# A change to a kernel

A Trainium2 kernel in Tile. Each change is traced through the code before it is run; then its result is given, and at the end why.

## The inputs

From the reference program:

~~~python
D_MODEL = 1024
BATCH = 1
SEQ = 512
DEPTH = 2
N_META = 16
CHUNK = 64
N_PAD = CHUNK - N_META
GDN_HEADS = D_MODEL // 128
GDN_DK = 128
GDN_DV = 128
GDN_QK = GDN_HEADS * GDN_DK
GDN_V = GDN_HEADS * GDN_DV
CONV_K = 5
CONV_DIM = 2 * GDN_QK + GDN_V
RET_HEADS = D_MODEL // 256
RET_DK = 256
RET_DV = 512
RET_QK = RET_HEADS * RET_DK
RET_V = RET_HEADS * RET_DV
ROPE_BASE = 10000.0
FFN_HIDDEN = -(-8 * D_MODEL // (3 * 256)) * 256
SPLIT_SIZES = (CONV_DIM, GDN_V, 2 * GDN_HEADS, 2 * GDN_HEADS, RET_QK, RET_QK, RET_V, RET_V, D_MODEL, D_MODEL)
N_IN = CONV_DIM + GDN_V + 4 * GDN_HEADS + 2 * RET_QK + 2 * RET_V + 2 * D_MODEL
EPS = 1e-6
kernel_name = "hybrid_gdn_retention_encoder"
_drawn_inputs = setup_inputs
def setup_inputs(seed: int = 0) -> dict:
    key = jax.random.key(seed)
    ks = jax.random.split(key, 20)
    f32 = jnp.float32
    def dense(k, shape, fan_in):
        return jax.random.normal(k, shape, f32) * (fan_in ** -0.5)
    def gain(k, shape):
        return 1.0 + 0.02 * jax.random.normal(k, shape, f32)
    x = jax.random.normal(ks[0], (BATCH, SEQ, D_MODEL), f32)
    meta_tokens = jax.random.normal(ks[1], (N_META, D_MODEL), f32)
    norm_mix = gain(ks[2], (DEPTH, D_MODEL))
    w_in = dense(ks[3], (DEPTH, D_MODEL, N_IN), D_MODEL)
    conv_w = dense(ks[4], (DEPTH, CONV_K, CONV_DIM), CONV_K)
    gdn_a_log = jnp.log(jax.random.uniform(ks[5], (DEPTH, 2, GDN_HEADS), f32, 1.0, 16.0))
    dt = jnp.exp(jax.random.uniform(ks[6], (DEPTH, 2, GDN_HEADS), f32, math.log(1e-3), math.log(1e-1)))
    gdn_dt_bias = dt + jnp.log(-jnp.expm1(-dt))
    gdn_norm = gain(ks[7], (DEPTH, GDN_DV))
    base_logit = jnp.log(2.0 ** (5.0 + jnp.arange(RET_HEADS, dtype=f32)) - 1.0)
    ret_decay_logit = base_logit + 0.1 * jax.random.normal(ks[8], (DEPTH, 2, RET_HEADS), f32)
    w_up_a = dense(ks[9], (DEPTH, GDN_V, D_MODEL), GDN_V)
    w_up_b = dense(ks[10], (DEPTH, RET_V, D_MODEL), RET_V)
    w_out = dense(ks[11], (DEPTH, D_MODEL, D_MODEL), D_MODEL)
    norm_ffn = gain(ks[12], (DEPTH, D_MODEL))
    w_ffn_in = dense(ks[13], (DEPTH, D_MODEL, 2 * FFN_HIDDEN), D_MODEL)
    w_ffn_out = dense(ks[14], (DEPTH, FFN_HIDDEN, D_MODEL), FFN_HIDDEN)
    norm_final = gain(ks[15], (D_MODEL,))
    return {"x": x, "meta_tokens": meta_tokens, "norm_mix": norm_mix, "w_in": w_in, "conv_w": conv_w,
            "gdn_a_log": gdn_a_log, "gdn_dt_bias": gdn_dt_bias, "gdn_norm": gdn_norm,
            "ret_decay_logit": ret_decay_logit, "w_up_a": w_up_a, "w_up_b": w_up_b, "w_out": w_out,
            "norm_ffn": norm_ffn, "w_ffn_in": w_ffn_in, "w_ffn_out": w_ffn_out, "norm_final": norm_final}
def setup_inputs(seed=0):
    import zlib
    import numpy as np
    out = dict(_drawn_inputs(seed))
    spreads = {}
    factors = {'gdn_norm': 5.774, 'norm_ffn': 2.815, 'norm_final': 2.862}
    for name, (base, spread) in spreads.items():
        noise = np.random.default_rng([zlib.crc32(name.encode()), seed]).standard_normal(out[name].shape)
        drawn = base * np.exp(spread * noise) if base else spread * noise
        out[name] = __import__('jax').numpy.asarray(drawn.astype(out[name].dtype))
    for name, factor in factors.items():
        out[name] = (out[name] * factor).astype(out[name].dtype)
    return out
~~~

## The kernel

This version passes the check below.

~~~python
from contextlib import ExitStack
import numpy as np
import concourse.bass as bass
import concourse.tile as tile
from concourse import mybir
from concourse._compat import with_exitstack
F32 = mybir.dt.float32
F32R = mybir.dt.float32r
AF = mybir.ActivationFunctionType
ALU = mybir.AluOpType
AX = mybir.AxisListType
PSUM = bass.MemoryType.PSUM
DRAM = bass.MemoryType.DRAM
P = 128
D = 1024
KT = D // P
NM = 16
SEQ = 512
L = NM + SEQ
NC = 4
NCH = NC + 1
DEPTH = 2
H = 8
RH = 4
DV = 512
FFN = 2816
FT = FFN // P
EPS = 1e-6
SW = L + 400
NA = 80.0
NB = 100.0
NL = 75.0
GF = 2
VERB = False
DC = 'sync'
DS = 'sync'
DL = 'gpsimd'
UB = 5
TB = 4
TCKW = dict(schedule_with_timeline_sim=True)
PRI = 300
WB = (2, 3)
C_Z, C_AB, C_QB, C_KB, C_VB, C_GB, C_GA, C_GT = 3072, 4096, 4128, 5152, 6176, 8224, 10272, 11296
def host_constants():
    j = np.arange(P)[:, None]
    i = np.arange(P)[None, :]
    f = np.float32
    big = f(-30000.0)
    blk = j // 32
    half = 64
    inv = 10000.0 ** (-np.arange(P, dtype=np.float64) / P)
    ang = inv[:, None] * np.arange(L, dtype=np.float64)[None, :]
    rel = (np.arange(SW)[None, :] - 400) - j
    cols = {
        "ident": np.eye(P),
        "ones": np.ones((P, P)),
        "triF": (j <= i) * 1.0,
        "triB": (j >= i) * 1.0,
        "maskF": np.where(i >= j, 0.0, big),
        "maskB": np.where(i <= j, 0.0, big),
        "lvF": ((j // half == i // half) & (blk % 2 == 1) & ((i // 32) % 2 == 0)) * 1.0,
        "lvB": ((j // half == i // half) & (blk % 2 == 0) & ((i // 32) % 2 == 1)) * 1.0,
        "bm": (blk == np.arange(4)[None, :]) * 1.0,
        "cos": np.cos(ang),
        "sin": np.sin(ang),
        "rel": rel,
    }
    off, n = {}, 0
    for k, v in cols.items():
        off[k] = (n, v.shape[1])
        n += v.shape[1]
    a = np.concatenate([np.asarray(v, f) for v in cols.values()], axis=1)
    return np.ascontiguousarray(a), off
CONST, COFF = host_constants()
def bc(ap, shape):
    return ap.to_broadcast(shape)
@with_exitstack
def trunk(ctx: ExitStack, tc: tile.TileContext, x, meta, norm_mix, w_in, conv_w, a_log, dt_bias, gdn_norm,
          ret_logit, w_up_a, w_up_b, w_out, norm_ffn, w_ffn_in, w_ffn_out, norm_final, constd, out):
    nc = tc.nc
    cp = ctx.enter_context(tc.tile_pool(name="cp", bufs=1))
    dp = ctx.enter_context(tc.tile_pool(name="dp", bufs=1, space=DRAM))
    wp = ctx.enter_context(tc.tile_pool(name="wp", bufs=2))
    xp = ctx.enter_context(tc.tile_pool(name="xp", bufs=1))
    tp = ctx.enter_context(tc.tile_pool(name="tp", bufs=TB))
    pmm = ctx.enter_context(tc.tile_pool(name="pmm", bufs=2, space=PSUM))
    pmx = ctx.enter_context(tc.tile_pool(name="pmx", bufs=2, space=PSUM))
    pmc = ctx.enter_context(tc.tile_pool(name="pmc", bufs=4, space=PSUM))
    def mm(o, l, r, start=True, stop=True):
        nc.tensor.matmul(o, lhsT=l, rhs=r, start=start, stop=stop)
    def stt(o, a, s, b, op0, op1, eng=None):
        (eng or nc.vector).scalar_tensor_tensor(out=o, in0=a, scalar=s, in1=b, op0=op0, op1=op1)
    def tt(o, a, b, op, eng=None):
        (eng or nc.vector).tensor_tensor(out=o, in0=a, in1=b, op=op)
    def ts(o, a, s, op, eng=None, s2=None, op2=None):
        kw = {} if op2 is None else {"op1": op2}
        (eng or nc.vector).tensor_scalar(out=o, in0=a, scalar1=s, scalar2=s2, op0=op, **kw)
    def act(o, a, f, **kw):
        nc.scalar.activation(o, a, f, **kw)
    def tmp(name="t"):
        return tp.tile([P, L + 4], F32, name=name, tag="t")
    def ctmp(name="u"):
        return tp.tile([P, L + 4], F32, name=name, tag="u", bufs=UB)
    def pt(name="px"):
        return pmx.tile([P, 512], F32, name=name, tag="mx")
    def ct(name="pc"):
        return pmc.tile([P, 512], F32, name=name, tag="mc")
    MUL, ADD, SUB, MIN = ALU.mult, ALU.add, ALU.subtract, ALU.min
    cst = {}
    for k in ("ident", "ones", "triF", "triB", "maskF", "maskB", "lvF", "lvB", "bm", "cos", "sin"):
        o, n = COFF[k]
        cst[k] = cp.tile([P, n], F32, name="c_" + k)
        nc.sync.dma_start(cst[k], constd[:, o:o + n])
    ident, ones = cst["ident"], cst["ones"]
    biasc = cp.tile([P, 4], F32, name="biasc")
    nc.vector.memset(biasc[:, 0:1], EPS)
    nc.vector.memset(biasc[:, 1:2], 4 * 256 * EPS)
    nc.vector.memset(biasc[:, 2:3], 4 * 128 * EPS * 4 * EPS)
    cw = cp.tile([P, DEPTH, 120], F32, name="cw")
    for l in range(DEPTH):
        raw = tp.tile([120, P], F32, name="cwr", tag="t")
        nc.sync.dma_start(raw, conv_w[l].rearrange("t (i p) -> (t i) p", p=P))
        ps = pt()
        nc.tensor.transpose(ps[:, :120], raw, ident[:120, :120])
        nc.vector.tensor_copy(cw[:, l, :], ps[:, :120])
    gain = cp.tile([P, 42], F32, name="gain")
    raw = tp.tile([42, P], F32, name="gr", tag="t")
    nc.sync.dma_start(raw[0:16, :], norm_mix.rearrange("l (i p) -> (l i) p", p=P))
    nc.sync.dma_start(raw[16:32, :], norm_ffn.rearrange("l (i p) -> (l i) p", p=P))
    nc.sync.dma_start(raw[32:40, :], norm_final.rearrange("(i p) -> i p", p=P))
    nc.sync.dma_start(raw[40:42, :], gdn_norm)
    ps = pt()
    nc.tensor.transpose(ps[:, :42], raw, ident[:42, :42])
    nc.vector.tensor_copy(gain, ps[:, :42])
    prm = cp.tile([P, 80], F32, name="prm")
    nc.sync.dma_start(prm[:, 0:32], a_log.rearrange("l d h -> (l d h)").partition_broadcast(P))
    nc.sync.dma_start(prm[:, 32:64], dt_bias.rearrange("l d h -> (l d h)").partition_broadcast(P))
    nc.sync.dma_start(prm[:, 64:80], ret_logit.rearrange("l d h -> (l d h)").partition_broadcast(P))
    def softplus(o, z, n):
        t = [tp.tile([P, 80], F32, name=f"sp{q}", tag="u", bufs=UB)[:, :n] for q in range(4)]
        y, s, s2, q = t
        act(y, z, AF.Abs)
        act(y, y, AF.Exp, scale=-1.0)
        ts(s, y, 2.0, ADD)
        nc.vector.reciprocal(s, s)
        tt(s, s, y, MUL)
        tt(s2, s, s, MUL)
        ts(q, s2, 1.0 / 15.0, MUL)
        for k in (13, 11, 9, 7, 5, 3):
            stt(q, q, 1.0 / k, s2, ADD, MUL)
        stt(q, q, 1.0, s, ADD, MUL)
        ts(s, z, 0.0, ALU.max)
        stt(o, q, 2.0, s, MUL, ADD)
    nea = cp.tile([P, 32], F32, name="nea")
    act(nea, prm[:, 0:32], AF.Exp)
    ts(nea, nea, -1.0, MUL)
    lg = cp.tile([P, 16], F32, name="lg")
    ts(lg, prm[:, 64:80], -1.0, MUL)
    softplus(lg, lg, 16)
    lgn = cp.tile([P, 16], F32, name="lgn")
    nc.vector.tensor_copy(lgn, lg)
    ts(lg, lg, -1.0, MUL)
    hd = dp.tile([KT, P, L], F32, name="hd")
    def split(hi, lo, src):
        nc.scalar.copy(hi, src)
        tt(lo, src, hi.bitcast(F32), SUB)
    def weights(src, c0, kt=8):
        with tc.high_priority(offset=PRI):
            raw = wp.tile([P, 8, P], F32, name="wraw", tag="wraw", bufs=WB[0])
            nc.sync.dma_start(raw[:, :kt], src[:, c0:c0 + P].rearrange("(k p) c -> p k c", p=P))
            hi = wp.tile([P, 8, P], F32R, name="whi", tag="whi", bufs=WB[1])
            lo = wp.tile([P, 8, P], F32R, name="wlo", tag="wlo", bufs=WB[1])
            split(hi[:, :kt], lo[:, :kt], raw[:, :kt])
        return hi, lo
    def mm3(ps, w, xh, xl, kt, n0, n, first=True, last=True, k0=0):
        hi, lo = w
        for k in range(kt):
            a, b = xh(k0 + k)[:, n0:n0 + n], xl(k0 + k)[:, n0:n0 + n]
            mm(ps[:, :n], hi[:, k, :], a, start=first and k == 0, stop=False)
            mm(ps[:, :n], hi[:, k, :], b, start=False, stop=False)
            mm(ps[:, :n], lo[:, k, :], a, start=False, stop=last and k == kt - 1)
    FULL = [(0, 264), (264, 264)]
    TAIL = [(NM, 512)]
    def rsqrt(dst, src, scale, bias):
        act(dst, src, AF.Ln, scale=scale, bias=bias)
        act(dst, dst, AF.Exp, scale=-0.5)
    def norm(hs, g0, halves):
        t0 = halves[0][0]
        accs = tmp("nacc")
        for i in range(KT):
            sq = accs if i == 0 else tmp("nsq")
            act(sq[:, t0:L], hs[i][:, t0:L], AF.Square)
            if i:
                tt(accs[:, t0:L], accs[:, t0:L], sq[:, t0:L], ADD)
        rs = tmp("nrs")
        for n0, n in halves:
            ps = pt("nps")
            mm(ps[:, :n], ones, accs[:, n0:n0 + n])
            rsqrt(rs[:, n0:n0 + n], ps[:, :n], 1.0 / D, biasc[:, 0:1])
        xh, xl = [], []
        for i in range(KT):
            xn = tmp("nxn")
            stt(xn[:, t0:L], hs[i][:, t0:L], gain[:, g0 + i:g0 + i + 1], rs[:, t0:L], MUL, MUL)
            a = xp.tile([P, L], F32R, name="xh", tag="xh", bufs=8)
            b = xp.tile([P, L], F32R, name="xl", tag="xl", bufs=8)
            split(a[:, t0:L], b[:, t0:L], xn[:, t0:L])
            xh.append(a)
            xl.append(b)
        return xh, xl
    with tc.tile_pool(name="ip", bufs=1) as ip:
        xt = ip.tile([P, NC, D], F32, name="xt")
        nc.sync.dma_start(xt, x[0].rearrange("(c p) d -> p c d", p=P))
        mt = ip.tile([NM, D], F32, name="mt")
        nc.sync.dma_start(mt, meta)
        hs = []
        for i in range(KT):
            h = ip.tile([P, L], F32, name="h0", tag="h0", bufs=8)
            ps = pt()
            for c in range(NC):
                nc.tensor.transpose(ps[:, c * P:(c + 1) * P], xt[:, c, i * P:(i + 1) * P], ident)
            nc.vector.tensor_copy(h[:, NM:L], ps)
            ps = pt()
            nc.tensor.transpose(ps[:, 0:NM], mt[:, i * P:(i + 1) * P], ident[:NM, :NM])
            nc.scalar.copy(h[:, 0:NM], ps[:, 0:NM])
            nc.sync.dma_start(hd[i], h)
            hs.append(h)
        xn = norm(hs, 0, FULL)
    for l in range(DEPTH):
        xn = layer(tc, nc, locals(), l, xn)
def layer(tc, nc, env, l, xn):
    (x, cp, dp, wp, xp, tp, mm, stt, tt, ts, act, tmp, ctmp, pt, ct, pmm, cst, ident, ones, biasc, cw, gain, prm, softplus,
     nea, lg, lgn, hd, split, weights, mm3, FULL, TAIL, rsqrt, norm, constd, out, w_in, w_up_a, w_up_b, w_out,
     w_ffn_in, w_ffn_out, MUL, ADD, SUB, MIN) = (env[k] for k in (
        "x", "cp", "dp", "wp", "xp", "tp", "mm", "stt", "tt", "ts", "act", "tmp", "ctmp", "pt", "ct", "pmm", "cst", "ident", "ones",
        "biasc", "cw", "gain", "prm", "softplus", "nea", "lg", "lgn", "hd", "split", "weights", "mm3", "FULL", "TAIL",
        "rsqrt", "norm", "constd", "out", "w_in", "w_up_a", "w_up_b", "w_out", "w_ffn_in", "w_ffn_out",
        "MUL", "ADD", "SUB", "MIN"))
    last = l == DEPTH - 1
    tail = TAIL if last else FULL
    t0 = NM if last else 0
    W = w_in[l]
    def acc(tiles):
        return lambda k: tiles[k]
    def project(src, c0, nt, xs, halves, consume, kts=(8,)):
        xh, xl = xs
        for t in range(nt):
            pss = [pmm.tile([P, 512], F32, name="mmps", tag="mm") for _ in halves]
            k0 = 0
            for j, kt in enumerate(kts):
                w = weights(src[k0 * P:(k0 + kt) * P], c0 + t * P, kt)
                for (n0, n), ps in zip(halves, pss):
                    mm3(ps, w, acc(xh), acc(xl), kt, n0, n, first=j == 0, last=j == len(kts) - 1, k0=k0)
                k0 += kt
            for (n0, n), ps in zip(halves, pss):
                consume(t, n0, n, ps[:, :n])
    od_a = dp.tile([H, P, L], F32, name="od_a", tag="od_a", bufs=2)
    od_b = dp.tile([16, P, L], F32, name="od_b", tag="od_b", bufs=2)
    zd = dp.tile([H, P, L], F32, name="zd", tag="zd", bufs=2)
    gd = dp.tile([16, P, L], F32, name="gd", tag="gd", bufs=2)
    msd = dp.tile([12, L], F32, name="msd", tag="msd", bufs=2)
    rsd = dp.tile([12, L], F32, name="rsd", tag="rsd", bufs=2)
    mixctx = ExitStack()
    sp = mixctx.enter_context(tc.tile_pool(name=f"sp{l}", bufs=1))
    gp = mixctx.enter_context(tc.tile_pool(name=f"gp{l}", bufs=2))
    rp = mixctx.enter_context(tc.tile_pool(name=f"rp{l}", bufs=1))
    g = sp.tile([P, 80], F32, name="g")
    beta = sp.tile([P, 2, NCH, H], F32, name="beta")
    gc = sp.tile([P, 2, NCH, H], F32, name="gc")
    gt = sp.tile([P, 2, NCH, H], F32, name="gt")
    negc = sp.tile([P, 2, NCH, H], F32, name="negc")
    sS = sp.tile([P, 2, NCH, H], F32, name="sS")
    eS = sp.tile([P, 2, NCH, H], F32, name="eS")
    grow = dp.tile([16, L], F32, name="grow", tag="grow", bufs=2)
    def scalars():
        ab = ctmp("ab")
        def consume(t, n0, n, ps):
            nc.vector.tensor_copy(ab[0:32, n0:n0 + n], ps[0:32])
        project(W, C_AB, 1, xn, FULL, consume)
        ps = ct("abt")
        for c in range(NC):
            nc.tensor.transpose(ps[:, c * 32:(c + 1) * 32], ab[0:32, NM + c * P:NM + (c + 1) * P], ident[:32, :32])
        nc.tensor.transpose(ps[0:NM, P:P + 32], ab[0:32, 0:NM], ident[:32, :32])
        abt = tp.tile([P, NCH, 2, 16], F32, name="abt", tag="t")
        nc.vector.memset(abt[:, NC], 0.0)
        nc.vector.tensor_copy(abt[:, 0:NC].rearrange("p c s h -> p (c s h)"), ps[:, 0:P])
        nc.vector.tensor_copy(abt[0:NM, NC].rearrange("p s h -> p (s h)"), ps[0:NM, P:P + 32])
        z = tp.tile([P, 80], F32, name="zz", tag="t")
        tt(z.rearrange("p (c h) -> p c h", c=NCH), abt[:, :, 0, :],
           bc(prm[:, 32 + 16 * l:48 + 16 * l].unsqueeze(1), [P, NCH, 16]), ADD)
        softplus(g, z, 80)
        g3 = g.rearrange("p (c h) -> p c h", c=NCH)
        tt(g3, g3, bc(nea[:, 16 * l:16 * l + 16].unsqueeze(1), [P, NCH, 16]), MUL)
        bsrc = abt[:, :, 1, :].rearrange("p c (d h) -> p d c h", d=2)
        for d in range(2):
            act(beta[:, d], bsrc[:, d], AF.Tanh, scale=0.5)
        ts(beta, beta, 0.5, MUL, s2=0.5, op2=ADD)
        g4 = g.rearrange("p (c d h) -> p d c h", c=NCH, d=2)
        ps = ct("gcps")
        tri = (cst["triF"], cst["triB"])
        for d in range(2):
            mm(ps[:, d * 32:(d + 1) * 32], tri[d], g4[:, d, 0:NC])
            mm(ps[:, 64 + d * 40:64 + d * 40 + 32], ones, g4[:, d, 0:NC])
            mm(ps[:, 64 + d * 40 + 32:64 + d * 40 + 40], ones[0:NM, :], g4[0:NM, d, NC])
            mm(ps[0:NM, 144 + d * 8:152 + d * 8], tri[d][0:NM, 0:NM], g4[0:NM, d, NC])
        nc.vector.memset(gc[:, :, NC], 0.0)
        nc.vector.tensor_copy(gc[:, :, 0:NC], ps[:, 0:64].rearrange("p (d c h) -> p d c h", d=2, c=NC))
        nc.vector.tensor_copy(gc[0:NM, :, NC], ps[0:NM, 144:160].rearrange("p (d h) -> p d h", d=2))
        nc.vector.tensor_copy(gt.rearrange("p d c h -> p (d c h)"), ps[:, 64:144])
        act(negc, gc, AF.Exp)
        ts(negc, negc, -1.0, MUL)
        tt(sS, gt, gc, SUB)
        act(sS, sS, AF.Exp)
        act(eS, gt, AF.Exp)
        for d in range(2):
            ps = ct("grps")
            nc.tensor.transpose(ps[0:32, 0:P], gc[:, d, 0:NC], ident)
            nc.tensor.transpose(ps[0:8, P:P + NM], gc[0:NM, d, NC], ident[:NM, :NM])
            gr = tp.tile([32, P + NM], F32, name="gr", tag="u", bufs=UB)
            nc.vector.tensor_copy(gr[:, 0:P], ps[0:32, 0:P])
            nc.vector.tensor_copy(gr[0:8, P:], ps[0:8, P:P + NM])
            for c in range(NC):
                getattr(nc, DC).dma_start(grow[d * 8:d * 8 + 8, NM + c * P:NM + (c + 1) * P], gr[c * 8:c * 8 + 8, 0:P])
            getattr(nc, DC).dma_start(grow[d * 8:d * 8 + 8, 0:NM], gr[0:8, P:])
    def tok(c):
        return (NM + c * P, P) if c < NC else (0, NM)
    def gdn_front(h, st):
        hh = h % 2
        qk = gp.tile([P, 2, L], F32, name="qk", tag="qk", bufs=2)
        v2 = ctmp("v2")
        for s in range(3):
            xc = ctmp("xc")
            nc.gpsimd.memset(xc[:, 0:2], 0.0)
            nc.gpsimd.memset(xc[:, L + 2:L + 4], 0.0)
            def consume(t, n0, n, ps):
                nc.scalar.copy(xc[:, 2 + n0:2 + n0 + n], ps)
            yield from units(W, s * 1024 + h * P, 1, xn, FULL, consume)
            ac = ctmp("ac")
            i = s * 8 + h
            ts(ac[:, :L], xc[:, 0:L], cw[:, l, i:i + 1], MUL)
            for t in range(1, 5):
                stt(ac[:, :L], xc[:, t:t + L], cw[:, l, t * 24 + i:t * 24 + i + 1], ac[:, :L], MUL, ADD)
            th = xc[:, :L]
            act(th, ac[:, :L], AF.Tanh, scale=0.5)
            stt(qk[:, s] if s < 2 else v2[:, :L], th, 1.0, ac[:, :L], ADD, MUL)
        q, k = qk[:, 0], qk[:, 1]
        ktok = gp.tile([P, NCH, P], F32, name="ktok", tag="ktok", bufs=2)
        vtok = gp.tile([P, NCH, P], F32, name="vtok", tag="vtok", bufs=2)
        pm = ct("kvm")
        for s, (src, dst) in enumerate(((k, ktok), (v2, vtok))):
            ps = ct("kvt")
            for c in range(NC):
                n0, n = tok(c)
                nc.tensor.transpose(ps[:, c * P:(c + 1) * P], src[:, n0:n0 + n], ident)
            nc.tensor.transpose(pm[0:NM, s * P:(s + 1) * P], src[:, 0:NM], ident)
            nc.scalar.copy(dst[:, 0:NC].rearrange("p c d -> p (c d)"), ps)
        nc.vector.tensor_copy(ktok[0:NM, NC], pm[0:NM, 0:P])
        nc.vector.tensor_copy(vtok[0:NM, NC], pm[0:NM, P:2 * P])
        ssk = st["ssk"]
        sq = ctmp("ksq")
        tt(sq[:, 0:512], ktok[:, 0:NC].rearrange("p c d -> p (c d)"), ktok[:, 0:NC].rearrange("p c d -> p (c d)"), MUL)
        nc.vector.tensor_reduce(out=ssk[:, hh, 0:NC], in_=sq[:, 0:512].rearrange("p (c d) -> p c d", c=NC), op=ADD, axis=AX.X)
        tt(sq[0:NM, 0:P], ktok[0:NM, NC], ktok[0:NM, NC], MUL)
        nc.vector.tensor_reduce(out=ssk[0:NM, hh, NC:NCH], in_=sq[0:NM, 0:P], op=ADD, axis=AX.X)
        st[h] = dict(q=q, k=k, ktok=ktok, vtok=vtok)
    def gdn_products(h, st):
        s = st[h]
        hh = h % 2
        q, k = s["q"], s["k"]
        kk, kq, km = ct("kk"), ct("kq"), ct("km")
        for c in range(NCH):
            n0, n = tok(c)
            a = kk[:, c * P:(c + 1) * P] if c < NC else km[0:NM, 0:NM]
            b = kq[:, c * P:(c + 1) * P] if c < NC else km[0:NM, NM:2 * NM]
            mm(a, k[:, n0:n0 + n], k[:, n0:n0 + n])
            mm(b, k[:, n0:n0 + n], q[:, n0:n0 + n])
        yield 0.4
        s["gr"], s["N"], s["P"], s["Pm"] = [], [], [], []
        cn = st["cn"]
        for d in range(2):
            gr = gp.tile([P, L], F32, name="gcr", tag="gcr", bufs=4)
            getattr(nc, DC).dma_start(gr, grow[d * 8 + h:d * 8 + h + 1, :].partition_broadcast(P))
            dd = tp.tile([P, NC, P], F32, name="dd", tag="u", bufs=UB)
            dm = gp.tile([NM, NM], F32, name="dm", tag="dm", bufs=2)
            mk = cst["maskF"] if d == 0 else cst["maskB"]
            for c in range(NCH):
                n0, n = tok(c)
                o = dd[:, c] if c < NC else dm
                stt(o, gr[0:n, n0:n0 + n], gc[0:n, d, c, h:h + 1], mk[0:n, 0:n], SUB, MIN)
            act(dd, dd, AF.Exp)
            act(dm, dm, AF.Exp)
            yield 1.6
            N = gp.tile([P, NC, P], F32, name="N", tag="NQ", bufs=8)
            Nm = gp.tile([32, 32], F32, name="Nm", tag="Nm", bufs=4)
            nc.vector.memset(Nm, 0.0)
            Pt = gp.tile([P, NC, P], F32, name="P", tag="P", bufs=4)
            Pm = gp.tile([NM, NM], F32, name="Pm", tag="Pm", bufs=6)
            for c in range(NC):
                stt(N[:, c], kk[:, c * P:(c + 1) * P], cn[:, d, c, hh:hh + 1], dd[:, c], MUL, MUL)
            stt(Nm[0:NM, 0:NM], km[0:NM, 0:NM], cn[0:NM, d, NC, hh:hh + 1], dm, MUL, MUL)
            yield 1.3
            j = hh * 2 + d
            src, srcm = N, Nm
            if d == 1:
                src = tp.tile([P, NC, P], F32, name="NT", tag="u", bufs=UB)
                nc.vector.transpose(src.rearrange("p c d -> p (c d)"), N.rearrange("p c d -> p (c d)"))
                srcm = gp.tile([32, 32], F32, name="NmT", tag="NmT", bufs=2)
                nc.vector.transpose(srcm, Nm)
            nd = dp.tile([P, NC, P], F32, name="nd", tag="nd", bufs=8)
            getattr(nc, DC).dma_start(nd, src)
            w0 = st["w0"]
            for c in range(NC):
                base = nd[:, c, :]
                blocks = bass.AP(base.tensor, base.offset, [[32 * NC * P + 32, 4], [NC * P, 32], [1, 32]])
                getattr(nc, DC).dma_start(w0[j * 16 + c * 4:j * 16 + c * 4 + 4, :].rearrange("b (r i) -> b r i", r=32), blocks)
            ndm = dp.tile([32, 32], F32, name="ndm", tag="ndm", bufs=8)
            getattr(nc, DC).dma_start(ndm, srcm)
            getattr(nc, DC).dma_start(w0[64 + j:65 + j, :], ndm.rearrange("r i -> (r i)").unsqueeze(0))
            tt(Pt.rearrange("p c d -> p (c d)"), kq, dd.rearrange("p c d -> p (c d)"), MUL)
            tt(Pm, km[0:NM, NM:2 * NM], dm, MUL)
            s["gr"].append(gr)
            s["N"].append(N)
            s["P"].append(Pt)
            s["Pm"].append(Pm)
            yield 1.2
    def gdn_decayed(h, st):
        s = st[h]
        for d in range(2):
            gr = s["gr"][d]
            act(gr, gr, AF.Exp)
            tt(gr, gr, s["q"], MUL)
        for c in range(NCH):
            n = tok(c)[1]
            vt = s["vtok"][0:n, c]
            ts(vt, vt, st["nk"][0:n, c, h % 2:h % 2 + 1], MUL)
        yield 2.2
    def gdn_solve(st):
        w0 = st["w0"]
        w3 = w0.rearrange("p (r i) -> p r i", r=32)
        nc.gpsimd.memset(w0[:, 0:1024:33], 1.0)
        for q in range(30, 0, -1):
            n = 31 - q
            t = gp.tile([68, 256], F32, name="st", tag="st", bufs=2)[:, :q * n].rearrange("p (j i) -> p j i", j=q)
            tt(t, bc(w3[:, 0:q, q:q + 1], [68, q, n]), bc(w3[:, q:q + 1, q + 1:32], [68, q, n]), MUL)
            tt(w3[:, 0:q, q + 1:32], w3[:, 0:q, q + 1:32], t, ADD)
            if q % 2:
                yield 1.05
        xd = dp.tile([68, 1024], F32, name="xd", tag="xd", bufs=2)
        getattr(nc, DC).dma_start(xd, w0)
        st["xd"] = xd
        yield 4.0
    def gdn_levels(h, d, st):
        s = st[h]
        j = (h % 2) * 2 + d
        xd = st["xd"]
        N = s["N"][d]
        qc = gp.tile([P, NC, 32], F32, name="qc", tag="qc", bufs=4)
        base = xd[j * 16:j * 16 + 16, :]
        getattr(nc, DC).dma_start(qc, bass.AP(base.tensor, base.offset, [[32, P], [4096, NC], [1, 32]]))
        A = gp.tile([P, NC, P], F32, name="QT", tag="NQ", bufs=8)
        B = gp.tile([P, NC, P], F32, name="QT2", tag="NQ", bufs=8)
        for c in range(NC):
            tt(A[:, c].rearrange("p (b i) -> p b i", b=4), bc(qc[:, c].unsqueeze(1), [P, 4, 32]),
               bc(cst["bm"].unsqueeze(2), [P, 4, 32]), MUL)
        ps = ct("tq")
        for c in range(NC):
            nc.tensor.transpose(ps[:, c * P:(c + 1) * P], A[:, c], ident)
        nc.scalar.copy(B.rearrange("p c d -> p (c d)"), ps)
        yield 1.0
        Q, T = (A, B) if d == 0 else (B, A)
        fl = lambda a: a.rearrange("p c d -> p (c d)")
        lv = cst["lvF"] if d == 0 else cst["lvB"]
        ps = ct("lvy")
        for c in range(NC):
            mm(ps[:, c * P:(c + 1) * P], N[:, c], T[:, c])
        Y = tp.tile([P, NC, P], F32, name="Y", tag="u", bufs=UB)
        tt(Y, ps.rearrange("p (c d) -> p c d", c=NC), bc(lv.unsqueeze(1), [P, NC, P]), MUL)
        yield 0.8
        lo, hi = slice(0, 64), slice(64, 128)
        a, b = (lo, hi) if d == 0 else (hi, lo)
        p1, p2 = ct("lvt"), ct("lvq")
        for c in range(NC):
            mm(p1[a, c * 64:(c + 1) * 64], Q[a, c, a], Y[a, c, a])
            mm(p2[:, c * P:(c + 1) * P], Y[:, c], Q[:, c])
        tt(T[a, :, a], T[a, :, a], p1[a, 0:256].rearrange("p (c d) -> p c d", c=NC), ADD)
        tt(fl(Q), fl(Q), p2, ADD)
        yield 1.3
        ps = ct("l64")
        for c in range(NC):
            mm(ps[b, c * 64:(c + 1) * 64], N[a, c, b], T[a, c, a])
        Y2 = gp.tile([P, NC, 64], F32, name="Y2", tag="Y2", bufs=2)
        nc.scalar.copy(Y2[b], ps[b, 0:256].rearrange("p (c d) -> p c d", c=NC))
        yield 0.7
        ps = ct("l64b")
        for c in range(NC):
            mm(ps[a, c * 64:(c + 1) * 64], Y2[b, c], Q[b, c, b])
        nc.vector.tensor_copy(Q[a, :, b], ps[a, 0:256].rearrange("p (c d) -> p c d", c=NC))
        Qm = gp.tile([NM, NM], F32, name="Qm", tag="Qm", bufs=6)
        mb = xd[64 + j:65 + j, :]
        if d == 0:
            getattr(nc, DC).dma_start(Qm, bass.AP(mb.tensor, mb.offset, [[32, NM], [1, NM]]))
        else:
            with nc.allow_non_contiguous_dma(reason="16 x 16 block, transposed"):
                getattr(nc, DC).dma_start(Qm, bass.AP(mb.tensor, mb.offset, [[1, NM], [32, NM]]))
        s["Q%d" % d], s["Qm%d" % d] = Q, Qm
        yield 0.7
    ORDER = ([NC, 0, 1, 2, 3], [3, 2, 1, 0, NC])
    def gdn_scan(hs, st):
        S = {}
        begun = set()
        for step in range(NCH):
            combos = []
            for h in hs:
                for d in range(2):
                    c = ORDER[d][step]
                    dead = last and c == NC
                    end = step == NCH - 1
                    if not (end and dead):
                        combos.append((h, d, c, dead, end) + tok(c))
            rs, xs = {}, {}
            for h, d, c, dead, end, n0, n in combos:
                s = st[h]
                if (h, d) not in S:
                    rs[h, d] = s["vtok"][0:n, c]
                    continue
                ps = ct("ks")
                mm(ps[0:n, 0:P], s["k"][:, n0:n0 + n], S[h, d])
                r = gp.tile([P, P], F32, name="r", tag="r", bufs=4)[0:n]
                stt(r, ps[0:n, 0:P], negc[0:n, d, c, h:h + 1], s["vtok"][0:n, c], MUL, ADD)
                rs[h, d] = r
                yield 0.35
            for h, d, c, dead, end, n0, n in combos:
                s, hh = st[h], h % 2
                ps = ct("yy")
                Q = s["Q%d" % d][:, c] if c < NC else s["Qm%d" % d]
                mm(ps[0:n, 0:P], Q, rs[h, d])
                xx = gp.tile([P, 2, P], F32, name="xx", tag="xx", bufs=4)
                if not end:
                    act(xx[0:n, 1], ps[0:n, 0:P], AF.Copy, scale=st["cs"][0:n, d, c, hh:hh + 1])
                if not dead:
                    ts(xx[0:n, 0], ps[0:n, 0:P], st["cc"][0:n, d, c, hh:hh + 1], MUL)
                xs[h, d] = xx
                yield 0.5
            for h, d, c, dead, end, n0, n in combos:
                s, xx, prev = st[h], xs[h, d], S.get((h, d))
                if not end:
                    p2 = ct("sn")
                    mm(p2[:, 0:P], s["ktok"][0:n, c], xx[0:n, 1])
                    S2 = gp.tile([P, P], F32, name="S", tag="S", bufs=8)
                    if prev is None:
                        nc.vector.tensor_copy(S2, p2[:, 0:P])
                    else:
                        stt(S2, prev, eS[:, d, c, h:h + 1], p2[:, 0:P], MUL, ADD)
                    S[h, d] = S2
                if not dead:
                    po = ct("oo")
                    Pt = s["P"][d][:, c] if c < NC else s["Pm"][d]
                    if prev is not None:
                        mm(po[:, 0:n], prev, s["gr"][d][:, n0:n0 + n], stop=False)
                    mm(po[:, 0:n], xx[0:n, 0], Pt, start=prev is None)
                    o = s["o"][:, n0:n0 + n]
                    if (h, c) in begun:
                        tt(o, o, po[:, 0:n], ADD)
                    else:
                        nc.scalar.copy(o, po[:, 0:n])
                        begun.add((h, c))
                yield 0.6
    def mean_square(row, sq, scale, bias):
        ms = ctmp("ms")[0:1]
        for n0, n in tail:
            ps = ct("oms")
            mm(ps[0:1, :n], ones[:, 0:1], sq[:, n0:n0 + n])
            ts(ms[:, n0:n0 + n], ps[0:1, :n], scale, MUL, s2=bias, op2=ADD)
        getattr(nc, DS).dma_start(msd[row:row + 1, t0:L], ms[:, t0:L])
    def gdn_out(h, st):
        s = st[h]
        o, q = s["o"], s["q"]
        getattr(nc, DS).dma_start(od_a[h, :, t0:L], o[:, t0:L])
        sq, q2 = ctmp("osq"), ctmp("q2")
        act(sq[:, t0:L], o[:, t0:L], AF.Square)
        act(q2[:, t0:L], q[:, t0:L], AF.Square)
        stt(sq[:, t0:L], q2[:, t0:L], 128.0 * 128.0 * EPS, sq[:, t0:L], MUL, ADD)
        yield 1.0
        mean_square(h, sq, 4.0 / 128.0, 4 * 128 * EPS * 4 * EPS)
        yield 1.0
    def gated(dst):
        def consume(t, n0, n, ps):
            th = tp.tile([P, 512], F32, name="gth", tag="th", bufs=2)
            act(th[:, :n], ps, AF.Tanh, scale=0.5)
            stt(dst[:, n0:n0 + n], th[:, :n], 1.0, ps, ADD, MUL)
        return consume
    def gdn_begin(gi, st):
        hs = (2 * gi, 2 * gi + 1)
        st["ssk"] = gp.tile([P, 2, NCH], F32, name="ssk", tag="ssk")
        nc.vector.memset(st["ssk"], 0.0)
        st["w0"] = gp.tile([68, 1024], F32, name="w0", tag="w0", bufs=1)
        for h in hs:
            yield from gdn_front(h, st)
            st[h]["o"] = gp.tile([P, L], F32, name="oacc", tag="oacc", bufs=2)
            if gi == 0 and h == 0:
                scalars()
    def gdn_chain(gi, st):
        hs = (2 * gi, 2 * gi + 1)
        nk = gp.tile([P, NCH, 2], F32, name="nk", tag="nk")
        ssv = st["ssk"].rearrange("p h c -> p c h")
        rk = gp.tile([P, NCH, 2], F32, name="rk", tag="rk")
        ts(rk, ssv, 4 * EPS, ADD)
        act(nk, rk, AF.Ln)
        act(nk, nk, AF.Exp, scale=0.5)
        ts(nk, nk, 0.5, MUL)
        nc.vector.reciprocal(rk, rk)
        cc = gp.tile([P, 2, NCH, 2], F32, name="cc", tag="cc")
        cs = gp.tile([P, 2, NCH, 2], F32, name="cs", tag="cs")
        for d in range(2):
            tt(cc[:, d], beta[:, d, :, 2 * gi:2 * gi + 2], rk, MUL)
            tt(cs[:, d], cc[:, d], sS[:, d, :, 2 * gi:2 * gi + 2], MUL)
        cn = gp.tile([P, 2, NCH, 2], F32, name="cn", tag="cn")
        ts(cn, cc, -1.0, MUL)
        st.update(nk=nk, cc=cc, cs=cs, cn=cn)
        yield 1.0
        for h in hs:
            yield from gdn_products(h, st)
        for h in hs:
            yield from gdn_decayed(h, st)
        yield from gdn_solve(st)
        for h in hs:
            gens = [gdn_levels(h, d, st) for d in range(2)]
            for stage in range(5):
                for gen in gens:
                    yield next(gen)
            for gen in gens:
                gen.close()
        yield from gdn_scan(hs, st)
        for pair in zip(*[gdn_out(h, st) for h in hs]):
            yield sum(pair)
    def retention(h):
        strip = rp.tile([P, SW], F32, name="strip", tag="strip")
        o0 = COFF["rel"][0]
        nc.sync.dma_start(strip, constd[:, o0:o0 + SW])
        for a0 in (0, SW // 2):
            sl = slice(a0, a0 + SW // 2)
            u = tmp("su")[:, 0:SW // 2]
            ts(u, strip[:, sl], lgn[:, 8 * l + 4 + h:8 * l + 5 + h], MUL)
            stt(strip[:, sl], strip[:, sl], lg[:, 8 * l + h:8 * l + h + 1], u, MUL, MIN)
        act(strip, strip, AF.Exp)
        tt(strip[:, 400:400 + P], strip[:, 400:400 + P], ident, ADD)
        rot = []
        for s, (c0, hv) in enumerate(((C_QB, tail), (C_KB, FULL))):
            pre = [tmp("rp0"), tmp("rp1")]
            def consume(t, n0, n, ps):
                nc.scalar.copy(pre[t][:, n0:n0 + n], ps)
            yield from units(W, c0 + h * 256, 2, xn, hv, consume)
            r = rp.tile([P, 2, L], F32, name="rot", tag="rot", bufs=2)
            u = tmp("ru")
            sl = slice(hv[0][0], L)
            cos, sin = cst["cos"][:, sl], cst["sin"][:, sl]
            tt(r[:, 0, sl], pre[0][:, sl], cos, MUL)
            tt(u[:, sl], pre[1][:, sl], sin, MUL)
            tt(r[:, 0, sl], r[:, 0, sl], u[:, sl], SUB)
            u = tmp("ru")
            tt(r[:, 1, sl], pre[0][:, sl], sin, MUL)
            tt(u[:, sl], pre[1][:, sl], cos, MUL)
            tt(r[:, 1, sl], r[:, 1, sl], u[:, sl], ADD)
            rot.append(r)
        q, k = rot
        for hz in (2 * h, 2 * h + 1):
            z = tmp("z")
            yield from units(W, C_Z + hz * P, 1, xn, tail, gated(z))
            getattr(nc, DS).dma_start(zd[hz, :, t0:L], z[:, t0:L])
        pr = []
        for c in range(NCH):
            m0, m = tok(c)
            o = rp.tile([P, L], F32, name="pr", tag="pr", bufs=5)
            base = 400 - m0
            for n0, n in tail:
                ps = pt("rs")
                for e in range(2):
                    mm(ps[0:m, :n], k[:, e, m0:m0 + m], q[:, e, n0:n0 + n], start=e == 0, stop=e == 1)
                tt(o[0:m, n0:n0 + n], ps[0:m, :n], strip[0:m, base + n0:base + n0 + n], MUL)
            pr.append(o)
            yield 1.8
        sqa = rp.tile([P, L], F32, name="rsq", tag="rsq", bufs=1)
        for dv in range(4):
            vc = tmp("rvc")
            def consume(t, n0, n, ps):
                nc.scalar.copy(vc[:, n0:n0 + n], ps)
            yield from units(W, C_VB + h * DV + dv * P, 1, xn, FULL, consume)
            vt = rp.tile([P, NCH, P], F32, name="rv", tag="rv", bufs=2)
            ps = pt("rvt")
            for c in range(NC):
                n0, n = tok(c)
                nc.tensor.transpose(ps[:, c * P:(c + 1) * P], vc[:, n0:n0 + n], ident)
            nc.scalar.copy(vt[:, 0:NC], ps.rearrange("p (c d) -> p c d", c=NC))
            pm = pt("rvm")
            nc.tensor.transpose(pm[0:NM, 0:P], vc[:, 0:NM], ident)
            nc.scalar.copy(vt[0:NM, NC], pm[0:NM, 0:P])
            gs = tmp("rg")
            yield from units(W, C_GB + h * DV + dv * P, 1, xn, tail, gated(gs))
            o = tmp("ro")
            sq = sqa if dv == 0 else tmp("rsq2")
            for n0, n in tail:
                ps = pt("rpv")
                for c in range(NCH):
                    m = tok(c)[1]
                    mm(ps[:, :n], vt[0:m, c], pr[c][0:m, n0:n0 + n], start=c == 0, stop=c == NCH - 1)
                act(sq[:, n0:n0 + n], ps[:, :n], AF.Square)
                tt(o[:, n0:n0 + n], ps[:, :n], gs[:, n0:n0 + n], MUL)
            getattr(nc, DS).dma_start(od_b[h * 4 + dv, :, t0:L], o[:, t0:L])
            if dv:
                tt(sqa[:, t0:L], sqa[:, t0:L], sq[:, t0:L], ADD)
            yield 4.5
        mean_square(H + h, sqa, 4.0 / DV, 4 * 256 * EPS)
    def merge_gates(i0, i1):
        for i in range(i0, i1):
            th = tmp("mg")
            def consume(t, n0, n, ps):
                act(th[:, n0:n0 + n], ps, AF.Tanh, scale=0.5)
            yield from units(W, C_GA + i * P, 1, xn, tail, consume)
            getattr(nc, DS).dma_start(gd[i, :, t0:L], th[:, t0:L])
    def units(src, c0, nt, xs, halves, consume):
        for t in range(nt):
            project(src, c0 + t * P, 1, xs, halves, lambda _, n0, n, ps: consume(t, n0, n, ps))
            yield 5.4
    def weave(a, na, b, nb):
        i = j = 0.0
        live = True
        for y in b:
            j += y
            while live and i * nb < j * na:
                x = next(a, None)
                live = x is not None
                i += x or 0.0
        for x in a:
            i += x
        if VERB and l == 0:
            print("weave", i, na, j, nb)
    for gi in range(4):
        st = {}
        weave(merge_gates(GF * gi, GF * gi + GF), GF * 5.4, gdn_begin(gi, st), 32.0)
        weave(gdn_chain(gi, st), NA, retention(gi), NB if gi < 3 else NL)
    mixctx.close()
    bpool = tc.tile_pool(name=f"bp{l}", bufs=1, reuse_waits="tile")
    bp = bpool.__enter__()
    def inverse_roots(r0, n):
        r = tp.tile([8, L], F32, name="ir", tag="u", bufs=UB)[0:n]
        getattr(nc, DL).dma_start(r[:, t0:L], msd[r0:r0 + n, t0:L])
        rsqrt(r[:, t0:L], r[:, t0:L], 1.0, 0.0)
        getattr(nc, DL).dma_start(rsd[r0:r0 + n, t0:L], r[:, t0:L])
    def spread(row):
        r = ctmp("rs")
        getattr(nc, DL).dma_start(r[:, t0:L], rsd[row:row + 1, t0:L].partition_broadcast(P))
        return r
    def split_tile(o):
        a = bp.tile([P, L], F32R, name="oh", tag="f", bufs=44)
        b = bp.tile([P, L], F32R, name="ol", tag="f", bufs=44)
        split(a[:, t0:L], b[:, t0:L], o[:, t0:L])
        return a, b
    def load_a():
        inverse_roots(0, 8)
        res = []
        for h in range(H):
            o, z, rs = tmp("lo"), ctmp("lz"), spread(h)
            getattr(nc, DL).dma_start(o[:, t0:L], od_a[h, :, t0:L])
            getattr(nc, DL).dma_start(z[:, t0:L], zd[h, :, t0:L])
            stt(o[:, t0:L], o[:, t0:L], gain[:, 40 + l:41 + l], rs[:, t0:L], MUL, MUL)
            tt(o[:, t0:L], o[:, t0:L], z[:, t0:L], MUL)
            res.append(split_tile(o))
        return [x[0] for x in res], [x[1] for x in res]
    def load_b():
        inverse_roots(8, 4)
        res = []
        for i in range(16):
            if i % 4 == 0:
                rs = spread(8 + i // 4)
            o = tmp("lo")
            getattr(nc, DL).dma_start(o[:, t0:L], od_b[i, :, t0:L])
            tt(o[:, t0:L], o[:, t0:L], rs[:, t0:L], MUL)
            res.append(split_tile(o))
        return [x[0] for x in res], [x[1] for x in res]
    oa = load_a()
    for _ in merge_gates(4 * GF, 16):
        pass
    ms = []
    for i in range(4):
        gts, mt = [], []
        for t in range(2):
            gt_ = tmp("ga")
            getattr(nc, DL).dma_start(gt_[:, t0:L], gd[2 * i + t, :, t0:L])
            gts.append(gt_)
            mt.append(bp.tile([P, L], F32, name="mrg", tag="mrg", bufs=8))
        def consume(t, n0, n, ps):
            stt(mt[t][:, n0:n0 + n], gts[t][:, n0:n0 + n], 1.0, ps, ADD, MUL)
        project(w_up_a[l], i * 256, 2, oa, tail, consume)
        ms += mt
    ob = load_b()
    mh, ml = [], []
    for i in range(8):
        gt_ = tmp("gb")
        getattr(nc, DL).dma_start(gt_[:, t0:L], gd[8 + i, :, t0:L])
        y = tmp("yb")
        def consume(t, n0, n, ps):
            stt(y[:, n0:n0 + n], gt_[:, n0:n0 + n], 1.0, ps, ADD, MUL)
        project(w_up_b[l], i * P, 1, ob, tail, consume, (8, 8))
        tt(y[:, t0:L], y[:, t0:L], ms[i][:, t0:L], ADD)
        a = xp.tile([P, L], F32R, name="xh", tag="xh", bufs=8)
        b = xp.tile([P, L], F32R, name="xl", tag="xl", bufs=8)
        split(a[:, t0:L], b[:, t0:L], y[:, t0:L])
        mh.append(a)
        ml.append(b)
    def residual(src, kts, xs, nxt):
        hs = []
        for i in range(8):
            h = tmp("hold")
            nc.sync.dma_start(h[:, t0:L], hd[i, :, t0:L])
            hn = bp.tile([P, L], F32, name="hn", tag="mrg", bufs=8)
            def consume(t, n0, n, ps):
                stt(hn[:, n0:n0 + n], ps, 0.5, h[:, n0:n0 + n], MUL, ADD)
            project(src, i * P, 1, xs, tail, consume, kts)
            if nxt:
                nc.sync.dma_start(hd[i, :, t0:L], hn[:, t0:L])
            hs.append(hn)
        return hs
    hs = residual(w_out[l], (8,), (mh, ml), True)
    x2 = norm(hs, 16 + 8 * l, tail)
    fh, fl_ = [], []
    for i in range(FT):
        gate = tmp("fg")
        project(w_ffn_in[l], i * P, 1, x2, tail, gated(gate))
        f = tmp("ff")
        def consume(t, n0, n, ps):
            tt(f[:, n0:n0 + n], gate[:, n0:n0 + n], ps, MUL)
        project(w_ffn_in[l], FFN + i * P, 1, x2, tail, consume)
        a, b = split_tile(f)
        fh.append(a)
        fl_.append(b)
    hs = residual(w_ffn_out[l], (8, 8, 6), (fh, fl_), not last)
    if not last:
        xn = norm(hs, 8 * (l + 1), FULL)
        bpool.__exit__(None, None, None)
        return xn
    accs = tmp("facc")
    for i in range(KT):
        sq = accs if i == 0 else tmp("fsq")
        act(sq[:, t0:L], hs[i][:, t0:L], AF.Square)
        if i:
            tt(accs[:, t0:L], accs[:, t0:L], sq[:, t0:L], ADD)
    rs = tmp("frs")
    ps = pt("fps")
    mm(ps, ones, accs[:, NM:L])
    rsqrt(rs[:, NM:L], ps, 1.0 / D, biasc[:, 0:1])
    fin = []
    for i in range(KT):
        stt(hs[i][:, t0:L], hs[i][:, t0:L], gain[:, 32 + i:33 + i], rs[:, t0:L], MUL, MUL)
    for c in range(NC):
        for j in range(2):
            ot = tp.tile([P, 512], F32, name="ot", tag="t")
            ps = pt("ops")
            for i in range(4):
                nc.tensor.transpose(ps[:, i * P:(i + 1) * P], hs[4 * j + i][:, NM + c * P:NM + (c + 1) * P], ident)
            (nc.scalar.copy if j else nc.vector.tensor_copy)(ot, ps)
            nc.sync.dma_start(out[0, c * P:(c + 1) * P, j * 512:(j + 1) * 512], ot)
    bpool.__exit__(None, None, None)
    return None
_INS = ["x", "meta_tokens", "norm_mix", "w_in", "conv_w", "gdn_a_log", "gdn_dt_bias", "gdn_norm", "ret_decay_logit",
        "w_up_a", "w_up_b", "w_out", "norm_ffn", "w_ffn_in", "w_ffn_out", "norm_final"]
def kernel(**inputs):
    import concourse.bacc as bacc
    from concourse.bass_utils import run_bass_kernel_spmd as run
    nc = bacc.Bacc("TRN2", target_bir_lowering=False, num_devices=1)
    arrays, args = {}, []
    given = [(n, np.ascontiguousarray(inputs[n])) for n in _INS] + [("const", CONST)]
    for name, a in given:
        arrays[f"in_{name}_dram"] = a
        args.append(nc.dram_tensor(f"in_{name}_dram", a.shape, mybir.dt.from_np(a.dtype), kind="ExternalInput").ap())
    args.append(nc.dram_tensor("out_0_dram", (1, SEQ, D), F32, kind="ExternalOutput").ap())
    with tile.TileContext(nc) as tc:
        trunk(tc, *args)
    r = run(nc, [arrays], core_ids=[0])
    return r.results[0]["out_0_dram"]
~~~

## The check

Each version is built for the chip and then run in the instruction-level simulator with its race detector on. The run must end, and the outputs must be finite and agree with the reference within bounds. A version can fail by a data race, a semaphore race, a deadlock, NaN or inf, wrong values, a read of memory that it has not written, or a refusal by the build. The simulator fills memory that was never written with NaN and refuses most reads of bytes that still belong to an earlier tile. Tile gives a tile its slot at its first write; tiles of one tag take their slots in the order in which the code first writes them, while other ready work may be reordered; a deadlock over slots is found when the kernel is built.

## Change 1, to the kernel above

~~~diff
--- before.py
+++ after.py
@@ -28,13 +28,13 @@
 EPS = 1e-6
 SW = L + 400
 NA = 80.0
-NB = 100.0
-NL = 75.0
+NB = 90.0
+FR = 0.7
 GF = 2
 VERB = False
 DC = 'sync'
 DS = 'sync'
-DL = 'gpsimd'
+DL = 'sync'
 UB = 5
 TB = 4
 TCKW = dict(schedule_with_timeline_sim=True)
@@ -261,8 +261,8 @@
     rsd = dp.tile([12, L], F32, name="rsd", tag="rsd", bufs=2)
     mixctx = ExitStack()
     sp = mixctx.enter_context(tc.tile_pool(name=f"sp{l}", bufs=1))
+    rp = mixctx.enter_context(tc.tile_pool(name=f"rp{l}", bufs=1))
     gp = mixctx.enter_context(tc.tile_pool(name=f"gp{l}", bufs=2))
-    rp = mixctx.enter_context(tc.tile_pool(name=f"rp{l}", bufs=1))
     g = sp.tile([P, 80], F32, name="g")
     beta = sp.tile([P, 2, NCH, H], F32, name="beta")
     gc = sp.tile([P, 2, NCH, H], F32, name="gc")
@@ -632,7 +632,7 @@
         yield from gdn_scan(hs, st)
         for pair in zip(*[gdn_out(h, st) for h in hs]):
             yield sum(pair)
-    def retention(h):
+    def retention(h, filler):
         strip = rp.tile([P, SW], F32, name="strip", tag="strip")
         o0 = COFF["rel"][0]
         nc.sync.dma_start(strip, constd[:, o0:o0 + SW])
@@ -662,10 +662,7 @@
             tt(r[:, 1, sl], r[:, 1, sl], u[:, sl], ADD)
             rot.append(r)
         q, k = rot
-        for hz in (2 * h, 2 * h + 1):
-            z = tmp("z")
-            yield from units(W, C_Z + hz * P, 1, xn, tail, gated(z))
-            getattr(nc, DS).dma_start(zd[hz, :, t0:L], z[:, t0:L])
+        yield from filler
         pr = []
         for c in range(NCH):
             m0, m = tok(c)
@@ -720,26 +717,46 @@
         for t in range(nt):
             project(src, c0 + t * P, 1, xs, halves, lambda _, n0, n, ps: consume(t, n0, n, ps))
             yield 5.4
+    def z_gates(h0, h1):
+        for h in range(h0, h1):
+            z = tmp("z")
+            yield from units(W, C_Z + h * P, 1, xn, tail, gated(z))
+            getattr(nc, DS).dma_start(zd[h, :, t0:L], z[:, t0:L])
     def weave(a, na, b, nb):
         i = j = 0.0
-        live = True
-        for y in b:
+        while j < nb:
+            y = next(b, None)
+            if y is None:
+                break
             j += y
-            while live and i * nb < j * na:
+            while a is not None and i * nb * FR < j * na:
                 x = next(a, None)
-                live = x is not None
-                i += x or 0.0
-        for x in a:
+                if x is None:
+                    a = None
+                    break
+                i += x
+        for x in a or ():
             i += x
         if VERB and l == 0:
             print("weave", i, na, j, nb)
+    def filling():
+        for h in range(3):
+            yield from retention(h, z_gates(2 * h, 2 * h + 2))
+        yield from z_gates(6, 8)
+        yield from merge_gates(4 * GF, 14)
+    fill = filling()
     for gi in range(4):
         st = {}
-        weave(merge_gates(GF * gi, GF * gi + GF), GF * 5.4, gdn_begin(gi, st), 32.0)
-        weave(gdn_chain(gi, st), NA, retention(gi), NB if gi < 3 else NL)
+        weave(gdn_begin(gi, st), 32.0, merge_gates(GF * gi, GF * gi + GF), GF * 5.4)
+        weave(gdn_chain(gi, st), NA, fill, NB)
+    for _ in fill:
+        pass
+    for _ in retention(3, merge_gates(14, 16)):
+        pass
     mixctx.close()
-    bpool = tc.tile_pool(name=f"bp{l}", bufs=1, reuse_waits="tile")
-    bp = bpool.__enter__()
+    bctx = ExitStack()
+    b0 = bctx.enter_context(tc.tile_pool(name=f"b0{l}", bufs=1, reuse_waits="tile"))
+    bp = bctx.enter_context(tc.tile_pool(name=f"bp{l}", bufs=1, reuse_waits="tile"))
     def inverse_roots(r0, n):
         r = tp.tile([8, L], F32, name="ir", tag="u", bufs=UB)[0:n]
         getattr(nc, DL).dma_start(r[:, t0:L], msd[r0:r0 + n, t0:L])
@@ -749,9 +766,10 @@
         r = ctmp("rs")
         getattr(nc, DL).dma_start(r[:, t0:L], rsd[row:row + 1, t0:L].partition_broadcast(P))
         return r
-    def split_tile(o):
-        a = bp.tile([P, L], F32R, name="oh", tag="f", bufs=44)
-        b = bp.tile([P, L], F32R, name="ol", tag="f", bufs=44)
+    def split_tile(o, low=False):
+        pool, tag, n = (b0, "f0", 18) if low else (bp, "f", 26)
+        a = pool.tile([P, L], F32R, name="oh", tag=tag, bufs=n)
+        b = pool.tile([P, L], F32R, name="ol", tag=tag, bufs=n)
         split(a[:, t0:L], b[:, t0:L], o[:, t0:L])
         return a, b
     def load_a():
@@ -774,11 +792,9 @@
             o = tmp("lo")
             getattr(nc, DL).dma_start(o[:, t0:L], od_b[i, :, t0:L])
             tt(o[:, t0:L], o[:, t0:L], rs[:, t0:L], MUL)
-            res.append(split_tile(o))
+            res.append(split_tile(o, 5 <= i < 14))
         return [x[0] for x in res], [x[1] for x in res]
     oa = load_a()
-    for _ in merge_gates(4 * GF, 16):
-        pass
     ms = []
     for i in range(4):
         gts, mt = [], []
@@ -829,13 +845,13 @@
         def consume(t, n0, n, ps):
             tt(f[:, n0:n0 + n], gate[:, n0:n0 + n], ps, MUL)
         project(w_ffn_in[l], FFN + i * P, 1, x2, tail, consume)
-        a, b = split_tile(f)
+        a, b = split_tile(f, i < 9)
         fh.append(a)
         fl_.append(b)
     hs = residual(w_ffn_out[l], (8, 8, 6), (fh, fl_), not last)
     if not last:
         xn = norm(hs, 8 * (l + 1), FULL)
-        bpool.__exit__(None, None, None)
+        bctx.close()
         return xn
     accs = tmp("facc")
     for i in range(KT):
@@ -858,7 +874,7 @@
                 nc.tensor.transpose(ps[:, i * P:(i + 1) * P], hs[4 * j + i][:, NM + c * P:NM + (c + 1) * P], ident)
             (nc.scalar.copy if j else nc.vector.tensor_copy)(ot, ps)
             nc.sync.dma_start(out[0, c * P:(c + 1) * P, j * 512:(j + 1) * 512], ot)
-    bpool.__exit__(None, None, None)
+    bctx.close()
     return None
 _INS = ["x", "meta_tokens", "norm_mix", "w_in", "conv_w", "gdn_a_log", "gdn_dt_bias", "gdn_norm", "ret_decay_logit",
         "w_up_a", "w_up_b", "w_out", "norm_ffn", "w_ffn_in", "w_ffn_out", "norm_final"]
~~~

### Trace

1. The diff, hunk by hunk.
- Constants: `NB` 100 to 90, `NL` removed, `FR = 0.7` added, `DL` from gpsimd to sync.
- Pools: `rp` is opened before `gp`.
- `retention(h, filler)`: the z loop becomes `yield from filler`.
- New `z_gates(h0, h1)`: tag `t`, stores to `zd`.
- `weave`: its outer loop becomes `while j < nb` with `next(b)`, and `FR` enters the inner test.
- New `filling()` and `fill`: retention 0..2, z 6..7, merge gates 8..13.
- Main loop: `gdn_begin` becomes `a`, `merge_gates` becomes `b`. `fill` spans four weaves and is drained afterwards. `retention(3, merge_gates(14, 16))` runs last.
- `bp` is split into `b0` (tag `f0`, 18 slots) and `bp` (`f`, 26 slots, plus `mrg`, 8). `split_tile` takes `low`.
- `load_b` uses low for 5..13, and the FFN for i < 9.
- The later `merge_gates(4 * GF, 16)` is removed, and exits become `bctx.close()`.

2. DL on sync. `getattr(nc, DL).dma_start(r[:, t0:L], msd[...])` moves fp32 to fp32, DRAM to SBUF and back, with no cast or accumulate. The Trainium skill's DMA page ties only those two to GpSimd, so SP is legal. One queue does not order the `rsd` store before the `rsd` load. Both name the tile `rsd`, and Tile places a semaphore wait on that tracked dependency.

3. Pool space. A tile of L = 528 fp32 is 2112 bytes. Before, 44 + 8 = 52 tiles gave 109824 bytes. After, 18 + 26 + 8 = 52 gives the same. `rp` and `gp` only swap places. Growth is zero.

4. Do 26 slots of `f` suffice? `load_a` writes 8 pairs, 16 tiles. `load_b` sends i = 0..4 and 14, 15 to `f`, 14 tiles, and 5..13 to `f0`, 18 tiles. The `f` demand reaches 30. Pairs 0..4 take the total to 26. Pairs 14 and 15 need four slots held by `oa`. The last readers of `oa` are in `project(w_up_a[l], ...)`, written before `load_b`, and need nothing from `ob`, so these slots free. In the FFN, i < 9 gives 18 in `f0` and i = 9..21 gives 26 in `f`: exactly full. The `ob` readers all precede it. No cycle.

5. Tag `t`, four slots, with `fill` suspended across weaves. The worst suspension holds `pre[0]` and `pre[1]`, and one `th` of `merge_gates` joins: three. In the dv loop only `vc` or `gs` is held over a yield of `units`. `abt` and `zz` of `scalars` come at gi = 0, before `fill` starts. `gdn_chain` uses tags `u` and `gp`. This does not exhaust four slots.

6. Who finishes `fill`? One retention yields 21.6 + 10.8 + 9 + 4 * 15.3 = 102.6. Three give 307.8, plus z 10.8, plus six gates 32.4, 351 in all. Four weaves take at least 360 if it lasts. Any remainder is run by `for _ in fill: pass`, including the stores after a final yield. `zd` rows 0..7 are thus written: 0..5 as fillers, 6 and 7 by `z_gates(6, 8)`. `gd` rows 8..13 come from `fill`, 14 and 15 from retention 3. `msd` rows 8..11 come after each last dv yield, which the drained generators do reach.

7. Who finishes `merge_gates(GF * gi, GF * gi + GF)`? In it, the store stands after the yield:
`yield from units(W, C_GA + i * P, 1, xn, tail, consume)` and then `getattr(nc, DS).dma_start(gd[i, :, t0:L], th[:, t0:L])`. `units` with nt = 1 projects and then yields 5.4.
Run at gi = 0, nb = 2 * 5.4 = 10.8:
- First trip: j = 0 < 10.8. `next(b)` projects gate 0 and yields. j = 5.4.
- Second trip: 5.4 < 10.8. `next(b)` resumes, stores `gd[0]`, projects gate 1, yields. j = 5.4 + 5.4.
- Third test: doubling is exact in floating point, so j equals `GF * 5.4` exactly, and `while j < nb` is false.

The generator is suspended before the store of `gd[1]`. After the loop only `for x in a or ()` runs, and this does not resume `b`. No name keeps `merge_gates`, so it is dropped.

8. Does the old code differ? It used `for x in a: i += x` with `merge_gates` as `a`, which resumed past the last yield. The swap of roles removed that drain.

9. Other trips. gi = 1 writes `gd[2]` and drops `gd[3]`; gi = 2 drops `gd[5]`; gi = 3 drops `gd[7]`. Could another writer fill them? `filling()` begins at `4 * GF` = 8, `retention(3, ...)` covers 14 and 15, and the late `merge_gates` call is gone. No line writes rows 1, 3, 5, 7.

10. The readers. In the `w_up_a` part, i = 0, t = 1: `dma_start(gt_[:, t0:L], gd[2 * i + t, :, t0:L])` reads `gd[1]` for columns 0..527 of layer 0. These bytes were never written, and `gd` is a fresh DRAM tile there. The simulator's fill is NaN. If these reads were let through, `stt(mt[t]..., gts[t]..., 1.0, ps, ADD, MUL)` would carry NaN into `mrg`, `y` and the later matmuls that use them. Tile orders readers behind writers that exist; here none exists, so neither a hang nor a race arises from it.

11. Remaining places. `gdn_begin` and `gdn_chain` as `a` are drained. `a = None` with `for x in a or ()` is safe. `bctx.close()` closes `bp` before `b0`, stack order. The closures in `retention`'s dv loop run inside the same `next`, so late binding of `vc` does not bite.

12. Weighing. The missing stores of `gd` rows 1, 3, 5, 7 are certain on every schedule, and the first consequence is the load of `gd[1]` in layer 0. The build should go through, since space and slots close. The forecast is a failure by a read of never-written memory. The same fault could be reported as NaN if only the later values are examined.

Verdict before the run: it reads memory that it has not written, or goes out of bounds (chance of passing: 3 in 100).

### Result

The version produced NaN or inf.

~~~text
NonfiniteError: gd_336 has 67584 nan elements, 100%
~~~

## Trying a fix

Steps 7, 9 and 10 found it: `gd_336` is the `gd` DRAM tile, and 67584 = 128 * 528 is one full row in layer 0, every element unwritten. A drain per group supplies the missing store, while `fill` must stay suspendable, so `weave` stays unchanged.

~~~diff
--- before.py
+++ after.py
@@ -748,5 +748,8 @@
     for gi in range(4):
         st = {}
-        weave(gdn_begin(gi, st), 32.0, merge_gates(GF * gi, GF * gi + GF), GF * 5.4)
+        gates = merge_gates(GF * gi, GF * gi + GF)
+        weave(gdn_begin(gi, st), 32.0, gates, GF * 5.4)
+        for _ in gates:
+            pass
         weave(gdn_chain(gi, st), NA, fill, NB)
     for _ in fill:
~~~

Resuming `gates` past its last yield emits the stores of rows 1, 3, 5 and 7 in both layers; `fill` and `retention(3, ...)` cover 8 to 15. No tile or byte is added. Tag `t` holds `th` beside at most two suspended `pre` tiles, or beside `abt` and `zz`, within four slots. The remaining risk is a second fault that the early stop hid, in the new pools or the suspended `fill`; the counts recounted there close. Chance of passing: 90 in 100.

The patched version passed the check.

The pass confirms that the missing stores were the fault, and the patch cures it: each group's second store is issued; it was not run on a chip. It gives up none of the change, since `fill` still spans the weaves and `FR` stays 0.7, and it adds no ordering between instructions beyond their place in the code. Keeping the four generators and draining them after the loop would also issue the four stores before the readers in program order; that form was not run. The pass does not establish the slot count for every suspension.

## Why change 1 failed

The deciding rule is in the code: work after a generator's yield happens only if the generator is resumed. Before the change `merge_gates` was argument `a` of `weave`. There the six yields of `gdn_begin` bring `j` to 32.4, and 10.8 * 32 is below 32.4 * 10.8, so the inner `while` calls `next(a, None)` once more and resumes it past its last yield; `for x in a` stood behind that as a drain for whatever was left. The NaN fill comes from the check. A chip (not run) would be harmed, since the code would load whatever those DRAM rows hold and feed it to `stt`.

The trace in hindsight. Step 7 decided it, and step 9 and step 10's load of the never-written `gd[1]` hold as well. Step 8 is right that the old code finished `merge_gates`, but false in naming the final `for x in a` as what resumed it: the inner `while` had already exhausted it, and that loop found nothing left. Step 12 already allowed for a NaN report, but its condition, "if only the later values are examined", is false: the message names the DRAM tile itself. The verdict's kind, a read of unwritten memory, was therefore not the kind reported.

Step 2's "ties only those two to GpSimd" agrees with the table of features enforced at build time in the Trainium skill's page on DMA bandwidth and descriptors. That page's table of issuing engines also puts indirect DMAs on GpSimd, but the moved DMAs are plain, so nothing changes.

The patched version keeps the pool split, the `DL` move and the shared `fill` at `FR = 0.7`, so the pass bears out the forecast of steps 2 to 6 that these parts build and run in the simulator. No second fault showed.

To carry over. When a change makes a generator the counted side of an interleaving loop, compare the sum of its yields with the loop's bound and check that something resumes it past the last yield, above all where a store follows that yield.
